# A change to a kernel

A Trainium2 kernel in raw Bass. Each change is traced through the code before it is run; then its result is given, and at the end why.

## The inputs

From the reference program:

~~~python
D_MODEL = 1024
BATCH = 1
SEQ = 256
DEPTH = 2
DEC_BATCH = 8
DEC_SEQ = 1
PAST_LEN = 2048
PAGE_SIZE = 128
POOL_WIDTH = D_MODEL // 2
LRU_WIDTH = D_MODEL - POOL_WIDTH
MIX_WIDTH = POOL_WIDTH + LRU_WIDTH
IN_WIDTH = POOL_WIDTH + 2 * LRU_WIDTH
POOL_WINDOWS = (2, 4, 8, 16)
N_POOL_GROUPS = len(POOL_WINDOWS)
POOL_GROUP_DIM = POOL_WIDTH // N_POOL_GROUPS
POOL_BUF = max(POOL_WINDOWS) - 1
N_LRU_HEADS = 8
LRU_HEAD_DIM = LRU_WIDTH // N_LRU_HEADS
CONV_WIDTH = 4
LRU_C = 8.0
D_FF = 128 * int(round(8 * D_MODEL / 3 / 128))
N_MOD = 9
ALPHA = (2 * DEPTH) ** 0.25
BETA = (8 * DEPTH) ** -0.25
LN_EPS = 1e-5
kernel_name = "hybrid_pool_rglru_macaron_deepnorm_step"
_drawn_inputs = setup_inputs
def setup_inputs(seed: int = 0) -> dict:
    key = jax.random.key(seed)
    ks = jax.random.split(key, 32)
    f32 = jnp.float32
    n = lambda k, s, sc: jax.random.normal(k, s, f32) * sc
    u = jax.random.uniform(ks[20], (DEPTH, LRU_WIDTH), f32, 0.9, 0.999)
    s = u ** (1.0 / LRU_C)
    lam = jnp.log(s) - jnp.log1p(-s)
    return {
        "x_prompt": n(ks[0], (BATCH, SEQ, D_MODEL), 1.0),
        "x_sample": n(ks[1], (DEC_BATCH, DEC_SEQ, D_MODEL), 1.0),
        "state_pool": n(ks[2], (DEPTH, DEC_BATCH, POOL_BUF, POOL_WIDTH), 1.0),
        "state_conv": n(ks[3], (DEPTH, DEC_BATCH, CONV_WIDTH - 1, LRU_WIDTH), 1.0),
        "state_rglru": n(ks[4], (DEPTH, DEC_BATCH, LRU_WIDTH), 0.5),
        "c_prompt": n(ks[5], (BATCH, D_MODEL), 1.0),
        "c_sample": n(ks[6], (DEC_BATCH, D_MODEL), 1.0),
        "w_ada": n(ks[7], (DEPTH, D_MODEL, N_MOD * D_MODEL), 0.1 * D_MODEL ** -0.5),
        "b_ada": n(ks[8], (DEPTH, N_MOD * D_MODEL), 0.01),
        "ffn1_wgu": n(ks[9], (DEPTH, D_MODEL, 2 * D_FF), D_MODEL ** -0.5),
        "ffn1_wdown": n(ks[10], (DEPTH, D_FF, D_MODEL), BETA * D_FF ** -0.5),
        "w_in": n(ks[11], (DEPTH, D_MODEL, IN_WIDTH), D_MODEL ** -0.5),
        "w_out": n(ks[12], (DEPTH, MIX_WIDTH, D_MODEL), BETA * MIX_WIDTH ** -0.5),
        "w_pool": n(ks[13], (DEPTH, N_POOL_GROUPS, POOL_GROUP_DIM, POOL_GROUP_DIM), POOL_GROUP_DIM ** -0.5),
        "pool_scale": 1.0 + n(ks[14], (DEPTH, POOL_WIDTH), 0.1),
        "conv_w": n(ks[15], (DEPTH, CONV_WIDTH, LRU_WIDTH), CONV_WIDTH ** -0.5),
        "conv_b": n(ks[16], (DEPTH, LRU_WIDTH), 0.01),
        "w_rg_a": n(ks[17], (DEPTH, N_LRU_HEADS, LRU_HEAD_DIM, LRU_HEAD_DIM), LRU_HEAD_DIM ** -0.5),
        "b_rg_a": n(ks[18], (DEPTH, LRU_WIDTH), 0.01),
        "w_rg_x": n(ks[19], (DEPTH, N_LRU_HEADS, LRU_HEAD_DIM, LRU_HEAD_DIM), LRU_HEAD_DIM ** -0.5),
        "b_rg_x": n(ks[21], (DEPTH, LRU_WIDTH), 0.01),
        "lru_lambda": lam,
        "ffn2_wgu": n(ks[22], (DEPTH, D_MODEL, 2 * D_FF), D_MODEL ** -0.5),
        "ffn2_wdown": n(ks[23], (DEPTH, D_FF, D_MODEL), BETA * D_FF ** -0.5),
        "ln_g": 1.0 + n(ks[24], (DEPTH, 3, D_MODEL), 0.02),
        "ln_b": n(ks[25], (DEPTH, 3, D_MODEL), 0.02),
    }
def setup_inputs(seed=0):
    import zlib
    import numpy as np
    out = dict(_drawn_inputs(seed))
    spreads = {}
    factors = {'b_rg_a': 26.194, 'b_rg_x': 8.0}
    for name, (base, spread) in spreads.items():
        noise = np.random.default_rng([zlib.crc32(name.encode()), seed]).standard_normal(out[name].shape)
        drawn = base * np.exp(spread * noise) if base else spread * noise
        out[name] = __import__('jax').numpy.asarray(drawn.astype(out[name].dtype))
    for name, factor in factors.items():
        out[name] = (out[name] * factor).astype(out[name].dtype)
    return out
~~~

## The kernel

This version passes the check below. Parts that the changes do not touch are left out, as marked.

~~~python
from contextlib import ExitStack
import concourse.bass as bass
from concourse import mybir
from concourse.alu_op_type import AluOpType as ALU
ACT = mybir.ActivationFunctionType
F32 = mybir.dt.float32
F32R = mybir.dt.float32r
AX_X = mybir.AxisListType.X
P = 128
SLOTS = 3
ADA_SLOTS = 4
WINDOWS = (2, 4, 8, 16)
VECTOR_STEPS = 176
class Own:
    def __init__(self, eng, sem):
        self.eng, self.sem, self.base, self.n = eng, sem, 0, 0
    def did(self, ins):
        ins.then_inc(self.sem, 1)
        self.n += 1
    def wait(self):
        self.eng.wait_ge(self.sem, self.base + self.n)
    def then(self, ins):
        self.did(ins)
        self.wait()
def trunk(nc: bass.Bass, x_prompt, x_sample, state_pool, state_conv, state_rglru, c_prompt, c_sample,
# ... lines 26 to 28 left out
    DEPTH, D, _ = w_in.shape
    TP = x_prompt.shape[1]
    B = x_sample.shape[0]
    T = TP + B
    DT = D // P
    FT = ffn1_wdown.shape[1] // P
    WT = pool_scale.shape[1] // P
    BUF = state_pool.shape[2]
    CW = conv_w.shape[1]
    NMOD = w_ada.shape[2] // D
    HD = w_rg_a.shape[2]
    C = 1 + B
    ALPHA = (2 * DEPTH) ** 0.25
    EPS = 1e-5 / ALPHA ** 2
    LRU_C = 8.0
    assert (TP, DT, FT, WT, CW, HD, BUF) == (256, 8, 21, 4, 4, 64, 15)
    UP_UNITS, DOWN_UNITS, IN_UNITS, OUT_UNITS = FT, 12, 6, 6
    UNITS = 2 * (UP_UNITS + DOWN_UNITS) + IN_UNITS + OUT_UNITS
    UP = (0, UP_UNITS + DOWN_UNITS + IN_UNITS + OUT_UNITS)
    DOWN = (UP[0] + UP_UNITS, UP[1] + UP_UNITS)
    IN = DOWN[0] + DOWN_UNITS
    OUT = IN + IN_UNITS
    ROUNDS = UNITS // SLOTS
    assert UNITS % SLOTS == 0
    OUT_PLAN = [(0, 2, 0), (2, 3, 0), (5, 3, 0), (5, 3, 1), (2, 3, 1), (0, 2, 1)]
    S1, SC1, G1, S2, SC2, G2, S3, SC3, G3 = range(NMOD)
    CHUNKS = 4
    HALVES = 2
    PIECES = 4
    N_PARAM = 17
    with ExitStack() as ctx:
        def sb(name, shape, dt=F32, c=ctx):
            return c.enter_context(nc.sbuf_tensor(name, shape, dt))
        def sem(name):
            return ctx.enter_context(nc.semaphore(name))
# ... lines 64 to 88 left out
            x_rows = sb("x_rows", [P, TP // P, D], c=c4)
            xs_rows = sb("xs_rows", [B, D], c=c4)
            c_rows = sb("c_rows", [C, D], c=c4)
            ys_rows = sb("ys_rows", [B, D], c=c4)
# ... lines 93 to 96 left out
        rstd = sb("rstd", [P, T])
# ... lines 98 to 103 left out
        ident = sb("ident", [P, P])
# ... lines 105 to 118 left out
        small = sb("small", [P, WT, B])
        h0 = sb("h0", [P, WT, B])
        wp = sb("wp", [P, WT, P])
        wg = sb("wg", [P, 2, WT, P])
        bank = [ctx.enter_context(nc.psum_tensor(f"bank{i}", [P, 512], F32)) for i in range(8)]
        ADA_PART = (6, 7)
        ADA_OUT = [(6, 6)] * NMOD
        ADA_OUT[S1], ADA_OUT[SC1] = (3, 3), (6, 5)
        MEAN, VAR = 4, 5
        GATE_BANKS = (4, 5, 0, 1, 4, 5, 0, 1)
        bias_mod = pT[:, 0:NMOD * DT].rearrange("p (v m) -> p v m", v=NMOD)
        ln_gT = pT[:, NMOD * DT:NMOD * DT + 3 * DT].rearrange("p (v m) -> p v m", v=3)
        ln_bT = pT[:, NMOD * DT + 3 * DT:NMOD * DT + 6 * DT].rearrange("p (v m) -> p v m", v=3)
        pscT, cbT, baT, bxT, lamT = (qT[:, WT * i:WT * (i + 1)] for i in (0, 5, 6, 7, 8))
        cwT = qT[:, WT:5 * WT].rearrange("p (k m) -> p k m", k=CW)
        c8, nc8 = sp[:, 0], sp[:, 1]
        x_landed = sem("x_landed")
        c_landed = sem("c_landed")
        param_landed = sem("param_landed")
# ... lines 138 to 140 left out
        y_stored = sem("y_stored")
# ... lines 142 to 166 left out
        normed = sem("normed")
        x_scaled = sem("x_scaled")
        x_ready = sem("x_ready")
        coef_ready = sem("coef_ready")
# ... lines 171 to 192 left out
        final_x = sem("final_x")
        fin_out = sem("fin_out")
        fin_read = sem("fin_read")
        lam_ready = sem("lam_ready")
        lam_exp = sem("lam_exp")
        vector_steps = sem("vector_steps")
# ... lines 199 to 206 left out
        def _(sync):
            with sync.Fori(0, DEPTH) as l:
                def slot_free(unit):
                    sync.wait_ge(lo_split, l * UNITS + unit + 1)
                def load_unit(unit, slot, halves):
                    slot_free(unit)
                    for dst, src in halves:
                        sync.dma_start(dst, src).then_inc(w_landed[slot], 16)
                def tiles(slot, c):
                    return raw[:, slot].rearrange("p (k c) -> p k c", c=c)
                def load_gate_up(f, tile, unit, slot):
                    half = raw[:, slot].rearrange("p (h k c) -> p h k c", h=2, c=P)
                    load_unit(unit, slot, [(half[:, h], gu_view[f][l, h, tile]) for h in range(2)])
                def load_down(f, pair, third, unit):
                    dst, src = tiles(third, 2 * P), down_view[f][l, third, pair]
                    load_unit(unit, third, [(dst[:, 0:4], src[:, 0:4]), (dst[:, 4:7], src[:, 4:7])])
                def load_ada(v, chunks=range(CHUNKS)):
                    for c in chunks:
                        sync.wait_ge(ada_used, l * (NMOD * CHUNKS) + (v * CHUNKS + c + 1))
                        sync.dma_start(ada_raw[:, c], ada_view[l, v, c // 2, c % 2]).then_inc(ada_landed[c], 16)
                def load_gate_ups(f, first, end=UP_UNITS // SLOTS):
                    with sync.Fori(first, end) as r:
                        for j in range(SLOTS):
                            load_gate_up(f, r * SLOTS + j, r * SLOTS + (UP[f] + j), j)
                def load_downs(f, first=0, end=DOWN_UNITS // SLOTS):
                    with sync.Fori(first, end) as pair:
                        for third in range(3):
                            load_down(f, pair, third, pair * SLOTS + (DOWN[f] + third))
# ... lines 235 to 259 left out
                              [(dst[:, 2 * k:2 * k + 2],
                                out_view[l, :, 4 * kh + 2 * k:4 * kh + 2 * k + 2, m * P:(m + n) * P])
                               for k in range(2)])
                load_ada(SC3, (2, 3))
                for j in range(SLOTS):
                    load_gate_up(1, j, UP[1] + j, j)
                load_ada(G3)
                load_gate_ups(1, 1)
                load_downs(1)
            sync.wait_ge(fin_read, DT)
            y_rows = z[:].rearrange("p m t -> p (m t)")[:, 0:2 * D].rearrange("p (a d) -> p a d", a=2)
            sync.dma_start(y_prompt.rearrange("o (a p) d -> p (o a) d", p=P), y_rows).then_inc(y_stored, 16)
            sync.dma_start(y_sample.rearrange("b o d -> (b o) d"), ys_rows[:]).then_inc(y_stored, 16)
            sync.wait_ge(y_stored, 32)
        @block.gpsimd
        def _(pool):
            pool.memset(ident[:], 0.0).then_inc(consts, 1)
            pool.memset(mean_w[:], 1.0 / D).then_inc(consts, 1)
            pool.memset(cT[:], 0.0).then_inc(consts, 1)
            pool.memset(eps[:], EPS).then_inc(consts, 1)
            pool.memset(wg[:], 0.0).then_inc(consts, 1)
            for g, w in enumerate(WINDOWS):
                pool.memset(inv_head[:, g, w - 1:16], 1.0 / w).then_inc(consts, 1)
                for t in range(w - 1):
                    pool.memset(inv_head[:, g, t:t + 1], 1.0 / (t + 1)).then_inc(consts, 1)
            n = 5 + WT + sum(w - 1 for w in WINDOWS)
            pool.wait_ge(consts, n)
            pool.affine_select(out=ident[:], in_=ident[:], compare_op=ALU.not_equal, fill=1.0, base=0,
                               pattern=[[-1, P]], channel_multiplier=1).then_inc(consts, 1)
            for k, (s, credit) in enumerate(((lo_split, SLOTS), (units_done, SLOTS), (gate_read, 3), (up_read, 3),
                                             (pair_read, 2), (ada_used, ADA_SLOTS), (part_ready, 2),
                                             (mod_read, 1), (h_ready, 1))):
                pool.memset(credits[:, k:k + 1], 0.0).then_inc(s, credit)
            with pool.Fori(0, DEPTH) as l:
                def load(dst, src):
                    pool.dma_start(dst, src).then_inc(param_landed, 16)
                lw = lambda a: a[l].rearrange("(r c) -> r c", c=P)
                nb, nl = NMOD * DT, 3 * DT
                load(p_rows[0:nb, :], lw(b_ada))
                load(p_rows[nb:nb + nl, :], ln_g[l].rearrange("i (r c) -> (i r) c", c=P))
                load(p_rows[nb + nl:nb + 2 * nl, :], ln_b[l].rearrange("i (r c) -> (i r) c", c=P))
                load(q_rows[0:WT, :], lw(pool_scale))
                load(q_rows[WT:5 * WT, :], conv_w[l].rearrange("k (r c) -> (k r) c", c=P))
                for i, a in ((5, conv_b), (6, b_rg_a), (7, b_rg_x), (8, lru_lambda)):
                    load(q_rows[i * WT:(i + 1) * WT, :], lw(a))
                load(s_rows[0:B * BUF, :], state_pool[l].rearrange("b t d -> (b t) d"))
                load(r_rows[0:B * (CW - 1), :], state_conv[l].rearrange("b t d -> (b t) d"))
                load(r_rows[24:24 + B, :], state_rglru[l])
                load(wp[:], w_pool[l].rearrange("g c d -> c g d"))
                for k, a in enumerate((w_rg_a, w_rg_x)):
                    for e in range(2):
                        heads = a[l].rearrange("(m e) i j -> e i m j", e=2)[e]
                        load(wg[HD * e:HD * (e + 1), k, :, HD * e:HD * (e + 1)], heads)
                pool.dma_start(pool_sample[l, :, 0:BUF - 1], state_pool[l, :, 1:BUF]).then_inc(stored, 16)
                pool.dma_start(conv_sample[l, :, 0:CW - 2], state_conv[l, :, 1:CW - 1]).then_inc(stored, 16)
                for i, (g, b) in enumerate(((last_ln[:, 0], last_ln[:, 1]), (ln_gT[:, 0], ln_bT[:, 0]),
                                            (ln_gT[:, 1], ln_bT[:, 1]))):
                    if i == 1:
                        pool.wait_ge(prep_read, l * 2 + 2)
                    wide = lambda a: a[:, m:m + 1].broadcast_to([P, T])
                    for m in range(DT):
                        pool.wait_ge(normed, l * (3 * DT) + (i * DT + m + 1))
                        pool.tensor_tensor(x[:, m], z[:, m], wide(g), ALU.mult).then_inc(x_scaled, 1)
                    for m in range(DT):
                        pool.wait_ge(x_scaled, l * (3 * DT) + (i * DT + m + 1))
                        pool.tensor_tensor(x[:, m], x[:, m], wide(b), ALU.add).then_inc(x_ready, 1)
                pool.wait_ge(rows_ready, (l + 1) * 3)
                for dst, a, b in ((pool_prompt[l, 0], 0, BUF), (pool_sample[l, :, BUF - 1], BUF, BUF + B),
                                  (conv_prompt[l, 0], 32, 32 + CW - 1),
                                  (conv_sample[l, :, CW - 2], 32 + CW - 1, 32 + CW - 1 + B),
                                  (h_prompt[l], 64, 65), (h_sample[l], 65, 65 + B)):
                    pool.dma_start(dst, s_rows[a:b, :]).then_inc(stored, 16)
                pool.wait_ge(stored, (l + 1) * (8 * 16))
        @block.tensor
        def _(pe):
            def transpose_rows(out, rows):
                return pe.transpose(out, rows, ident[0:rows.shape[0], 0:rows.shape[0]])
# ... lines 337 to 351 left out
            def layer(l):
                def unit_ready(unit):
                    pe.wait_ge(lo_split, l * UNITS + unit + (1 + SLOTS))
                def product(out, hi, lo, r_hi, r_lo, start, stop, done=None):
                    pe.matmul(out, hi, r_hi, start=start, stop=False)
                    pe.matmul(out, hi, r_lo, start=False, stop=False)
                    mm = pe.matmul(out, lo, r_hi, start=False, stop=stop)
                    if stop and done is not None:
                        mm.then_inc(done, 1)
                    return mm
                def weight(slot, i):
                    return w_hi[:, slot, i * P:(i + 1) * P], w_lo[:, slot, i * P:(i + 1) * P]
                def ada_part(v, h):
                    if h == 0 and v != SC1:
                        pe.wait_ge(mod_read, l * NMOD + (v + 1))
                    pe.wait_ge(part_ready, l * (NMOD * HALVES) + (v * HALVES + h + 1))
                    for k in range(DT):
                        c = 2 * h + k // 4
                        if k % 4 == 0:
                            pe.wait_ge(ada_landed[c], (l * NMOD + (v + 1)) * 16)
                        for g in range(4):
                            mm = pe.matmul(bank[ADA_PART[h]][32 * g:32 * g + 32, 0:P], cT[:, k, :],
                                           ada_raw[:, c, k % 4, g * P:(g + 1) * P], start=k == 0, stop=k == DT - 1,
                                           tile_position=(0, 32 * g))
                        if k % 4 == 3:
                            mm.then_inc(ada_used, 1)
                def ada_turn(v, h):
                    pe.wait_ge(part_ready, l * (NMOD * HALVES) + (v * HALVES + h + 3))
                    mm = pe.transpose(bank[ADA_OUT[v][h]][:, (h + 1) * P:(h + 2) * P], part[:, h], ident[:])
                    if h:
                        mm.then_inc(mod_out, 1)
                    elif v == SC1:
                        mm.then_inc(half_out, 1)
                def ada_rest(v):
                    ada_part(v, 1)
                    ada_turn(v, 0)
                    ada_turn(v, 1)
                def ada(v):
                    ada_part(v, 0)
                    ada_rest(v)
                def mean(i):
                    pe.wait_ge(sums_ready, l * 3 + (i + 1))
                    pe.matmul(bank[MEAN][:, 0:T], mean_w[:], zsum[:], start=True, stop=True).then_inc(stat_out, 1)
                def variance(i):
                    for m in range(DT):
                        if m % 2 == 0:
                            pe.wait_ge(squared, l * (3 * DT // 2) + (i * DT // 2 + m // 2 + 1))
                        mm = pe.matmul(bank[VAR][:, 0:T], mean_w[:], sq[:, m], start=m == 0, stop=m == DT - 1)
                    mm.then_inc(stat_out, 1)
                def norm_beside(i, v, after):
                    ada_part(v, 0)
                    mean(i)
                    ada_rest(v)
                    variance(i)
                    ada_part(after, 0)
                def inputs_ready(first, k):
                    pe.wait_ge(m_ready, l * (3 * DT + 2) + (first + k + 1))
                def down_pair(f, pair, gate):
                    for third in range(3):
                        unit_ready(DOWN[f] + 3 * pair + third)
                        pe.wait_ge(h_ready, l * (2 * FT) + (f * FT + 7 * (third + 1) + 1))
                        if third == 0:
                            pe.wait_ge(up_read, l * (2 * FT) + (f * FT + FT - 2 + min(pair, 1) + 3))
                            pe.wait_ge(pair_read, l * 8 + (f * 4 + pair + 1))
                        for i in range(2):
                            for k in range(7):
                                mm = product(bank[2 * (pair % 2) + i][:, 0:T], *weight(third, 2 * k + i),
                                             h_hi[:, 7 * third + k], h_lo[:, 7 * third + k],
                                             third == 0 and k == 0, third == 2 and k == 6)
                        mm.then_inc(units_done, 1)
                        if pair == 0 and third == 0:
                            ada_turn(gate, 0)
                            ada_turn(gate, 1)
                def feed_forward(f, vectors):
                    with pe.Fori(0, UP_UNITS // SLOTS) as r:
                        for j in range(SLOTS):
                            if j == 0 and f == 0:
                                pe.wait_ge(prep_read, l * 2 + 2)
                            if j == 1 and f == 1:
                                pe.wait_ge(rows_ready, l * 3 + 3)
                            unit_ready(r * SLOTS + (UP[f] + j))
                            turn = l * (2 * FT) + r * SLOTS + (f * FT + j + 1)
                            pe.wait_ge(gate_read, turn)
                            if j == 0:
                                pe.wait_ge(up_read, turn)
                                for k in range(DT):
                                    inputs_ready(f * (2 * DT + 2), k)
                                    product(bank[2 * j][:, 0:T], *weight(j, k), m_hi[:, k], m_lo[:, k],
                                            k == 0, k == DT - 1, gate_done)
                                    product(bank[2 * j + 1][:, 0:T], *weight(j, DT + k), m_hi[:, k], m_lo[:, k],
                                            k == 0, k == DT - 1, units_done)
                                continue
                            for k in range(DT):
                                product(bank[2 * j][:, 0:T], *weight(j, k), m_hi[:, k], m_lo[:, k],
                                        k == 0, k == DT - 1, gate_done)
                            pe.wait_ge(up_read, turn)
                            for k in range(DT):
                                product(bank[2 * j + 1][:, 0:T], *weight(j, DT + k), m_hi[:, k], m_lo[:, k],
                                        k == 0, k == DT - 1, units_done)
                    if f == 0:
                        ada_part(vectors[0], 0)
                    ada_part(vectors[0], 1)
                    for pair in range(4):
                        down_pair(f, pair, vectors[0])
                        if pair == 1 and len(vectors) > 1:
                            ada(vectors[1])
# ... lines 458 to 471 left out
                def recurrence_gates():
                    pe.wait_ge(xc_ready, l + 1)
                    pe.wait_ge(in_read, l * 4 + 4)
                    for i, b in enumerate(GATE_BANKS):
                        if i >= 4:
                            pe.wait_ge(sig_done, l * (2 * WT) + i - 3)
                        pe.matmul(bank[b][:, 0:T], wg[:, i // WT, i % WT, :], xc[:, i % WT, :],
                                  start=True, stop=True).then_inc(gate_mm, 1)
                for u in range(IN_UNITS):
                    if u == 4:
                        ada_rest(G2)
                    if u == 5:
                        recurrence_gates()
                        pe.wait_ge(sig_done, l * (2 * WT) + 6)
                    unit_ready(IN + u)
                    if u == 3:
                        pe.wait_ge(in_read, l * 4 + 1)
                    steps = [(i, k) for i in range(2) for k in range(DT)]
                    if u == 0:
                        steps.sort(key=lambda step: step[1])
# ... lines 492 to 519 left out
                def turn_rows():
                    for b, src, a, n in ((2, up, TP, BUF + B), (3, ul, TP, CW - 1 + B), (4, hs, TP - 1, 1 + B)):
                        for m in range(WT):
                            t = pe.transpose(bank[b][0:n, m * P:(m + 1) * P], src[:, m, a:a + n], ident[:])
                        t.then_inc(rows_out, 1)
                pe.wait_ge(out_read, l * 3 + 1)
                norm_beside(1, SC3, G3)
                turn_rows()
                feed_forward(1, [G3])
                mean(2)
                variance(2)
            with pe.Fori(0, DEPTH) as l:
                layer(l)
            for m in range(DT):
                pe.wait_ge(final_x, m + 1)
                b = bank[m % 2]
                if m >= 2:
                    pe.wait_ge(fin_read, m - 1)
                for a in range(TP // P):
                    pe.transpose(b[:, a * P:(a + 1) * P], x[:, m, a * P:(a + 1) * P], ident[:])
                pe.transpose(b[0:B, TP:TP + P], x[:, m, TP:T], ident[:]).then_inc(fin_out, 1)
        @block.scalar
        def _(act):
            act.dma_start(c_rows[0:1, :], c_prompt).then_inc(c_landed, 16)
            act.dma_start(c_rows[1:C, :], c_sample).then_inc(c_landed, 16)
            act.dma_start(xs_rows[:], x_sample.rearrange("b o d -> (b o) d")).then_inc(x_landed, 16)
            act.dma_start(x_rows[:], x_prompt.rearrange("o (a p) d -> p (o a) d", p=P)).then_inc(x_landed, 16)
            act.wait_ge(c_landed, 32)
            act.activation(c_rows[:], c_rows[:], ACT.Silu).then_inc(c_silu, 1)
            def layer(l):
                def split(unit, rounds, slot):
                    act.wait_ge(w_landed[slot], (l * ROUNDS + rounds + 1) * 32)
                    act.wait_ge(units_done, l * UNITS + unit + 1)
                    act.activation(w_hi[:, slot], raw[:, slot], ACT.Copy).then_inc(hi_split, 1)
                def split_at(unit):
                    split(unit, unit // SLOTS, unit % SLOTS)
                def ada_copy(v, halves=(0, 1)):
                    for h in halves:
                        act.wait_ge(ada_used, l * (NMOD * CHUNKS) + (v * CHUNKS + 2 * h + 2 + ADA_SLOTS))
                        act.activation(part[:, h], bank[ADA_PART[h]][:, 0:P], ACT.Copy).then_inc(part_ready, 1)
                def norm(i, v):
                    act.activation(spare[:], eps[:], ACT.Sqrt)
                    if v is not None:
                        ada_copy(v, (0,))
                    for g in range(DT // 2):
                        act.wait_ge(centred, l * (3 * DT // 2) + (i * DT // 2 + g + 1))
                        act.activation(sq[:, 2 * g:2 * g + 2], z[:, 2 * g:2 * g + 2], ACT.Square).then_inc(squared, 1)
                    if v is not None:
                        ada_copy(v, (1,))
                    act.wait_ge(stat_out, l * 6 + (2 * i + 2))
                    act.activation(rstd[:], bank[VAR][:, 0:T], ACT.Sqrt, bias=eps[:]).then_inc(std_ready, 1)
                def modulate(i, piece, m0=0, n=DT):
                    def full(m):
                        act.wait_ge(normed, l * (3 * DT) + (i * DT + m + 1))
                        act.activation(sq[:, m, 0:TP], z[:, m, 0:TP], ACT.Identity, scale=coef[:, 0, m, 0:1],
                                       bias=coef[:, 1, m, 0:1]).then_inc(m_full, 1)
                    def high(m):
                        act.wait_ge(m_full, l * (3 * DT) + (i * DT + m + 1))
                        act.activation(m_hi[:, m], sq[:, m], ACT.Copy).then_inc(m_hi_done, 1)
                    act.wait_ge(coef_ready, l * PIECES + (piece + 1))
                    full(m0)
                    act.wait_ge(sample_full, l * PIECES + (piece + 1))
                    high(m0)
                    full(m0 + 1)
                    for m in range(m0 + 2, m0 + n):
                        full(m)
                        high(m - 1)
                    high(m0 + n - 1)
                def feed_forward(f, vectors):
                    with act.Fori(0, UP_UNITS // SLOTS) as r:
                        for j in range(SLOTS):
                            n = UP[f] + j + 2
                            split(r * SLOTS + n, r + n // SLOTS, n % SLOTS)
                            turn = l * (2 * FT) + r * SLOTS + (f * FT + j + 1)
                            act.wait_ge(gate_done, turn)
                            act.activation(gate_act[:], bank[2 * j][:, 0:T], ACT.Silu).then_inc(gate_read, 1)
                            act.wait_ge(up_read, turn + 3)
                            act.activation(h_hi[:, r * SLOTS + j], h_full[:], ACT.Copy).then_inc(h_hi_done, 1)
                    ada_copy(vectors[0])
                    for i in range(DOWN_UNITS - (2 if f else 0)):
                        split_at(DOWN[f] + i + 2)
                        if i == 1 and f == 0:
                            act.wait_ge(lam_ready, l + 1)
                            act.activation(sp[:, 4], sp[:, 3], ACT.Exp).then_inc(lam_exp, 1)
                        if i == 5 and len(vectors) > 1:
                            ada_copy(vectors[1])
                split_at(0)
                ada_copy(S1)
                ada_copy(SC1, (0,))
                modulate(0, 0, 0, 4)
                ada_copy(SC1, (1,))
                modulate(0, 1, 4, 4)
                split_at(1)
                feed_forward(0, [G1, S2])
                norm(0, SC2)
                modulate(1, 2)
                for i in range(IN_UNITS):
                    if i == 4:
                        ada_copy(G2)
                    if i < 5:
                        split_at(IN + i + 2)
                    if i >= 4:
                        act.wait_ge(x_ready, l * (3 * DT) + 2 * DT)
                        act.wait_ge(units_done, l * UNITS + IN + i + 1 + SLOTS)
                        for j in range(2):
                            o = act.activation(z[:, WT + 2 * (i - 4) + j], bank[2 * (i % 3) + j][:, 0:T],
                                               ACT.Copy)
                        o.then_inc(gates_read, 1)
                    if i == 4:
                        for n, gb in enumerate(GATE_BANKS):
# ... lines 630 to 632 left out
                            act.activation(dst[:, m], bank[gb][:, 0:T], ACT.Sigmoid,
                                           bias=b[:, m:m + 1]).then_inc(sig_done, 1)
                        act.wait_ge(sig_done, (l + 1) * (2 * WT))
                        for m in range(WT):
# ... lines 637 to 645 left out
                act.wait_ge(ypool_done, (l + 1) * WT)
                act.activation(m_hi[:, 0:WT], z[:, 0:WT], ACT.Copy).then_inc(m_hi_done, 1)
                split_at(OUT + 1)
                ada_copy(S3, (0,))
                act.wait_ge(ratio_ready, l + 1)
                act.activation(rg[:], tt[:], ACT.Sqrt).then_inc(root_done, 1)
                ada_copy(S3, (1,))
                act.wait_ge(gates_read, l * 2 + 2)
                act.activation(z[:, WT:], z[:, WT:], ACT.Gelu_apprx_tanh).then_inc(gelu_done, 1)
                act.wait_ge(ylru_done, l + 1)
                act.activation(m_hi[:, WT:], z[:, WT:], ACT.Copy).then_inc(m_hi_done, 1)
                for i in range(OUT_UNITS):
                    split_at(OUT + i + 2)
                norm(1, SC3)
                modulate(2, 3)
                feed_forward(1, [G3])
                norm(2, None)
            with act.Fori(0, DEPTH) as l:
                layer(l)
        @block.vector
        def _(dve):
            own = Own(dve, vector_steps)
            n_consts = 6 + WT + sum(w - 1 for w in WINDOWS)
            dve.wait_ge(consts, n_consts)
            own.did(dve.memset(last_ln[:, 0], 1.0))
            own.did(dve.memset(last_ln[:, 1], 0.0))
            dve.wait_ge(init_out, 1)
            dve.tensor_copy(cT[:, :, 0:C], bank[0][:, 0:DT * C].rearrange("p (m c) -> p m c", c=C))\
               .then_inc(init_read, 1)
            for m in range(DT):
                dve.wait_ge(init_out, 2 + m)
                dve.tensor_copy(z[:, m], bank[1 + m % 4][:, 0:T]).then_inc(normed, 1)
            prologue = own.n
            def layer(l):
                own.base, own.n = l * VECTOR_STEPS + prologue, 0
                def split(unit, slot):
                    dve.wait_ge(hi_split, l * UNITS + unit + 1)
                    dve.tensor_tensor(w_lo[:, slot], raw[:, slot], w_hi[:, slot].bitcast(F32), ALU.subtract)\
                       .then_inc(lo_split, 1)
                def half_turned(v, h):
                    return bank[ADA_OUT[v][h]][:, (h + 1) * P:(h + 2) * P]\
                        .rearrange("p (m c) -> p m c", c=32)[:, :, 0:C]
                def bias(v, m0, n):
                    return bias_mod[:, v, m0:m0 + n].unsqueeze(2).broadcast_to([P, n, C])
                def finish_vector(v):
                    dve.wait_ge(mod_out, l * NMOD + (v + 1))
                    if v == SC1:
                        dve.tensor_tensor(mod[:, v, 4:8], half_turned(v, 1), bias(v, 4, 4), ALU.add).then_inc(mod_read, 1)
                    else:
                        both = bank[ADA_OUT[v][0]][:, P:3 * P].rearrange("p (m c) -> p m c", c=32)[:, :, 0:C]
                        dve.tensor_tensor(mod[:, v], both, bias(v, 0, DT), ALU.add).then_inc(mod_read, 1)
                    if v in (G1, G2, G3):
                        factor = (1.0 if v == G2 else 0.5) / ALPHA
                        dve.wait_ge(mod_read, l * NMOD + (v + 2))
                        own.did(dve.tensor_scalar(mod[:, v], mod[:, v], factor, factor, ALU.mult, ALU.add))
                def coefficients(shift, scale, g, b, m0=0, n=DT):
                    own.wait()
                    t = slice(m0, m0 + n)
                    g, b = (a[:, t].unsqueeze(2).broadcast_to([P, n, C]) for a in (g, b))
                    own.then(dve.tensor_tensor(coef[:, 1, t], mod[:, scale, t], b, ALU.mult))
                    own.did(dve.tensor_tensor(coef[:, 1, t], coef[:, 1, t], mod[:, shift, t], ALU.add))
                    dve.tensor_tensor(coef[:, 0, t], mod[:, scale, t], g, ALU.mult).then_inc(coef_ready, 1)
                def modulate_samples(piece, m0=0, n=DT):
                    t = slice(m0, m0 + n)
                    dve.wait_ge(coef_ready, l * PIECES + (piece + 1))
                    own.then(dve.tensor_tensor(sq[:, t, TP:T], z[:, t, TP:T], coef[:, 0, t, 1:C], ALU.mult))
                    dve.tensor_tensor(sq[:, t, TP:T], sq[:, t, TP:T], coef[:, 1, t, 1:C], ALU.add)\
                       .then_inc(sample_full, 1)
                def split_input(i, m0=0, n=DT):
                    for m in range(m0, m0 + n):
                        dve.wait_ge(m_hi_done, l * (3 * DT + 2) + (m + 1 + (0, DT, 2 * DT + 2)[i]))
                        dve.tensor_tensor(m_lo[:, m], sq[:, m], m_hi[:, m].bitcast(F32), ALU.subtract)\
                           .then_inc(m_ready, 1)
                def residual(tiles, gate, read, first, last):
                    own.wait()
                    for m, b in tiles:
                        dve.wait_ge(x_ready, l * (3 * DT) + ({G1: 0, G2: DT, G3: 2 * DT}[gate] + m + 1))
                        own.did(dve.scalar_tensor_tensor(z[:, m, 0:TP], bank[b][:, 0:TP], mod[:, gate, m, 0:1],
                                                         x[:, m, 0:TP], ALU.mult, ALU.add))
# ... lines 725 to 732 left out
                    for m, _ in tiles:
# ... lines 734 to 737 left out
                        else:
                            dve.tensor_tensor(zsum[:], zsum[:], z[:, m], ALU.add).then_inc(sums_ready, 1)
                def norm(i, shift=None, scale=None, units=()):
                    dve.wait_ge(stat_out, l * 6 + (2 * i + 1))
                    for g in range(DT // 2):
                        a = 2 * g
                        dve.tensor_tensor(z[:, a:a + 2], z[:, a:a + 2],
                                          bank[MEAN][:, 0:T].unsqueeze(1).broadcast_to([P, 2, T]),
                                          ALU.subtract).then_inc(centred, 1)
                    for unit in units:
                        split(unit, unit % SLOTS)
                    if scale is not None:
                        finish_vector(scale)
                        dve.wait_ge(mod_read, l * NMOD + (scale + 2))
                        coefficients(shift, scale, ln_gT[:, i], ln_bT[:, i])
                    dve.wait_ge(centred, (l * 3 + (i + 1)) * (DT // 2))
                    dve.wait_ge(std_ready, l * 3 + (i + 1))
                    own.did(dve.reciprocal(rstd[:], rstd[:]))
                    own.wait()
                    own.then(dve.tensor_tensor(z[:, :, TP:T], z[:, :, TP:T],
                                               rstd[:, TP:T].unsqueeze(1).broadcast_to([P, DT, B]), ALU.mult))
                    for m in range(DT):
                        dve.tensor_tensor(z[:, m, 0:TP], z[:, m, 0:TP], rstd[:, 0:TP], ALU.mult).then_inc(normed, 1)
                        if m == 1 and scale is not None:
                            modulate_samples(i + 2)
                def negative_lambda():
                    own.did(dve.tensor_scalar(sp[:, 2], lamT, -1.0, None, ALU.mult))
                    own.wait()
                    dve.tensor_tensor(sp[:, 3], sp[:, 2], lamT, ALU.min).then_inc(lam_ready, 1)
                    dve.wait_ge(lam_ready, l + 1)
                def softplus():
                    own.did(dve.tensor_scalar(sp[:, 2], sp[:, 2], 0.0, None, ALU.max))
                    dve.wait_ge(lam_exp, l + 1)
                    e, zz, z2, p = sp[:, 4], sp[:, 5], sp[:, 6], sp[:, 7]
# ... lines 772 to 782 left out
                def feed_forward(f, gate, between):
                    with dve.Fori(0, UP_UNITS // SLOTS) as r:
                        for j in range(SLOTS):
                            n = UP[f] + j + 2
                            split(r * SLOTS + n, n % SLOTS)
                            turn = l * (2 * FT) + r * SLOTS + (f * FT + j + 1)
                            dve.wait_ge(units_done, l * UNITS + r * SLOTS + (UP[f] + j + 1 + SLOTS))
                            dve.wait_ge(gate_read, turn + 3)
                            dve.wait_ge(h_ready, turn)
                            dve.tensor_tensor(h_full[:], gate_act[:], bank[2 * j + 1][:, 0:T], ALU.mult)\
                               .then_inc(up_read, 1)
                            dve.wait_ge(h_hi_done, turn)
                            dve.tensor_tensor(h_lo[:, r * SLOTS + j], h_full[:],
                                              h_hi[:, r * SLOTS + j].bitcast(F32), ALU.subtract)\
                               .then_inc(h_ready, 1)
                    for i in range(DOWN_UNITS):
                        n = DOWN[f] + i + 2
                        if n < UNITS and i < DOWN_UNITS - 1:
                            split(n, n % SLOTS)
                        if i == 0 and f == 0:
                            negative_lambda()
                        if i == 1:
                            finish_vector(between[0])
                        if i == 3 and f == 0:
                            softplus()
                        if i == 5 and len(between) > 1:
                            finish_vector(between[1])
                        if i % 3 == 2:
                            pair = i // 3
                            dve.wait_ge(units_done, l * UNITS + (DOWN[f] + i + 1 + SLOTS))
                            residual([(2 * pair + i, 2 * (pair % 2) + i) for i in range(2)], gate,
                                     (pair_read, l * 8 + (f * 4 + pair + 1 + 2)), 0, DT - 1)
# ... lines 815 to 871 left out
                def window_sums():
                    own.wait()
                    dve.wait_ge(in_read, l * 4 + 2)
                    own.then(dve.tensor_tensor(win_a[:, :, 1:TP + BUF], up[:, :, 1:TP + BUF], up[:, :, 0:TP + BUF - 1],
                                               ALU.add))
                    for g, (dst, src) in ((1, (win_b, win_a)), (2, (win_a, win_b)), (3, (win_b, win_a))):
                        w = WINDOWS[g]
                        own.then(dve.tensor_tensor(dst[:, g:WT, w - 1:TP + BUF], src[:, g:WT, w - 1:TP + BUF],
                                                   src[:, g:WT, w // 2 - 1:TP + BUF - w // 2], ALU.add))
# ... lines 881 to 918 left out
                own.then(dve.tensor_tensor(rg[:], av[:], av[:], ALU.mult))
                dve.scalar_tensor_tensor(tt[:], rg[:], 1.0, tt[:], ALU.add, ALU.mult).then_inc(ratio_ready, 1)
                own.did(dve.tensor_tensor(hs[:, :, TP:T], av[:, :, TP:T], h0[:], ALU.mult))
                dve.wait_ge(m_hi_done, l * (3 * DT + 2) + (2 * DT + 1))
# ... lines 923 to 926 left out
                own.then(dve.tensor_tensor(ig[:], ig[:], rg[:], ALU.mult))
                for m in range(WT):
                    own.did(dve.tensor_tensor_scan(hs[:, m, 0:TP], av[:, m, 0:TP], ig[:, m, 0:TP], 0.0,
                                                   ALU.mult, ALU.add))
                own.then(dve.tensor_tensor(hs[:, :, TP:T], hs[:, :, TP:T], ig[:, :, TP:T], ALU.add))
                own.wait()
                finish_vector(S3)
                dve.wait_ge(gelu_done, l + 1)
                dve.tensor_tensor(z[:, WT:], z[:, WT:], hs[:], ALU.mult).then_inc(ylru_done, 1)
                dve.wait_ge(m_hi_done, l * (3 * DT + 2) + (2 * DT + 2))
                dve.tensor_tensor(m_lo[:, WT:], z[:, WT:], m_hi[:, WT:].bitcast(F32), ALU.subtract)\
                   .then_inc(m_ready, 1)
                for i, (m0, n, kh) in enumerate(OUT_PLAN):
                    if i < OUT_UNITS - 2:
                        split(OUT + i + 2, (OUT + i + 2) % SLOTS)
                    if kh:
                        dve.wait_ge(units_done, l * UNITS + (OUT + i + 1 + SLOTS))
                        residual([(m, m) for m in range(m0, m0 + n)], G2, (out_read, l * 3 + (i - 2)), 5, 1)
                def turn_rows():
                    for i, (b, n) in enumerate(((2, BUF + B), (3, CW - 1 + B), (4, 1 + B))):
                        dve.wait_ge(rows_out, l * 3 + i + 1)
                        dve.tensor_copy(s_rows[32 * i:32 * i + n, :], bank[b][0:n, :]).then_inc(rows_ready, 1)
                norm(1, S3, SC3, [UP[1], UP[1] + 1])
                split_input(2)
                turn_rows()
                feed_forward(1, G3, [G3])
                norm(2)
                assert own.n == VECTOR_STEPS, own.n
            with dve.Fori(0, DEPTH) as l:
                layer(l)
            for m in range(DT):
                dve.wait_ge(normed, DEPTH * (3 * DT) + m + 1)
                dve.tensor_scalar(x[:, m], z[:, m], ln_gT[:, 2, m:m + 1], ln_bT[:, 2, m:m + 1], ALU.mult, ALU.add)\
                   .then_inc(final_x, 1)
            y_rows = z[:].rearrange("p m t -> p (m t)")[:, 0:2 * D].rearrange("p (a d) -> p a d", a=2)
            dve.wait_ge(final_x, DT)
            for m in range(DT):
                dve.wait_ge(fin_out, m + 1)
                dve.tensor_copy(y_rows[:, :, m * P:(m + 1) * P], bank[m % 2][:, 0:TP].rearrange("p (a d) -> p a d", a=2))
                dve.tensor_copy(ys_rows[:, m * P:(m + 1) * P], bank[m % 2][0:B, TP:TP + P]).then_inc(fin_read, 1)
_INS = ['x_prompt', 'x_sample', 'state_pool', 'state_conv', 'state_rglru', 'c_prompt', 'c_sample', 'w_ada', 'b_ada',
        'ffn1_wgu', 'ffn1_wdown', 'w_in', 'w_out', 'w_pool', 'pool_scale', 'conv_w', 'conv_b', 'w_rg_a', 'b_rg_a',
        'w_rg_x', 'b_rg_x', 'lru_lambda', 'ffn2_wgu', 'ffn2_wdown', 'ln_g', 'ln_b']
def kernel(**inputs):
    import numpy as _np
    import concourse.bacc as _bacc
    from concourse import mybir as _mybir
    from concourse.bass_utils import run_bass_kernel_spmd as _run
    depth, decs, buf, width = inputs['state_pool'].shape
# ... lines 976 to 981 left out
    for name in _INS:
        a = _np.ascontiguousarray(inputs[name])
        arrays[f"in_{name}_dram"] = a
        args.append(nc.dram_tensor(f"in_{name}_dram", a.shape, _mybir.dt.from_np(a.dtype), kind="ExternalInput").ap())
    for i, shape in enumerate(outs):
        args.append(nc.dram_tensor(f"out_{i}_dram", shape, _mybir.dt.float32, kind="ExternalOutput").ap())
# ... lines 988 to 991 left out
~~~

## The check

Each version is built for the chip and then run in the instruction-level simulator with its race detector on. The run must end, and the outputs must be finite and agree with the reference within bounds. A version can fail by a data race, a semaphore race, a deadlock, NaN or inf, wrong values, a read of memory that it has not written, or a refusal by the build. The simulator fills memory that was never written with NaN and refuses most reads of bytes that still belong to an earlier tile. The race detector takes semaphore waits and drains, with what follows from them, as order. Queue order serves between TensorE's matmuls and transposes, except in the row-tile case below; on another engine it does not order a compute instruction's write after an earlier compute instruction's read, whatever the distance. It also counts as data races, when nothing orders them, two engines on one PSUM bank and 32-partition quadrant, reads included; two matmuls from different row tiles of one tiling mode into one bank and quadrant; and two Pool instructions in which different Q7 cores both read or both write the same 16 partitions, the cores being counted from each operand's start partition. A wait on an engine's compute instruction covers its earlier compute instructions. Most reads of SBUF or PSUM bytes last written under another tensor's name are refused, padding included.

## Change 1, to the kernel above

~~~diff
--- before.py
+++ after.py
@@ -125,6 +125,7 @@
         ADA_OUT = [(6, 6)] * NMOD
         ADA_OUT[S1], ADA_OUT[SC1] = (3, 3), (6, 5)
         MEAN, VAR = 4, 5
+        FIN_BANKS = 8
         GATE_BANKS = (4, 5, 0, 1, 4, 5, 0, 1)
         bias_mod = pT[:, 0:NMOD * DT].rearrange("p (v m) -> p v m", v=NMOD)
         ln_gT = pT[:, NMOD * DT:NMOD * DT + 3 * DT].rearrange("p (v m) -> p v m", v=3)
@@ -404,6 +405,11 @@
                     ada_rest(v)
                     variance(i)
                     ada_part(after, 0)
+                    if i == 0:
+                        ada_part(after, 1)
+                def keep_warm(n):
+                    for _ in range(n):
+                        pe.matmul(bank[ADA_PART[1]][:, 0:P], ident[:], ident[:], start=True, stop=True)
                 def inputs_ready(first, k):
                     pe.wait_ge(m_ready, l * (3 * DT + 2) + (first + k + 1))
                 def down_pair(f, pair, gate):
@@ -478,8 +484,9 @@
                         pe.matmul(bank[b][:, 0:T], wg[:, i // WT, i % WT, :], xc[:, i % WT, :],
                                   start=True, stop=True).then_inc(gate_mm, 1)
                 for u in range(IN_UNITS):
-                    if u == 4:
-                        ada_rest(G2)
+                    if u == 1:
+                        ada_turn(G2, 0)
+                        ada_turn(G2, 1)
                     if u == 5:
                         recurrence_gates()
                         pe.wait_ge(sig_done, l * (2 * WT) + 6)
@@ -526,15 +533,17 @@
                 norm_beside(1, SC3, G3)
                 turn_rows()
                 feed_forward(1, [G3])
+                keep_warm(8)
                 mean(2)
+                keep_warm(6)
                 variance(2)
             with pe.Fori(0, DEPTH) as l:
                 layer(l)
             for m in range(DT):
                 pe.wait_ge(final_x, m + 1)
-                b = bank[m % 2]
-                if m >= 2:
-                    pe.wait_ge(fin_read, m - 1)
+                b = bank[m % FIN_BANKS]
+                if m >= FIN_BANKS:
+                    pe.wait_ge(fin_read, m - FIN_BANKS + 1)
                 for a in range(TP // P):
                     pe.transpose(b[:, a * P:(a + 1) * P], x[:, m, a * P:(a + 1) * P], ident[:])
                 pe.transpose(b[0:B, TP:TP + P], x[:, m, TP:T], ident[:]).then_inc(fin_out, 1)
@@ -614,7 +623,7 @@
                 norm(0, SC2)
                 modulate(1, 2)
                 for i in range(IN_UNITS):
-                    if i == 4:
+                    if i == 1:
                         ada_copy(G2)
                     if i < 5:
                         split_at(IN + i + 2)
@@ -652,9 +661,10 @@
                 ada_copy(S3, (1,))
                 act.wait_ge(gates_read, l * 2 + 2)
                 act.activation(z[:, WT:], z[:, WT:], ACT.Gelu_apprx_tanh).then_inc(gelu_done, 1)
+                split_at(OUT + 2)
                 act.wait_ge(ylru_done, l + 1)
                 act.activation(m_hi[:, WT:], z[:, WT:], ACT.Copy).then_inc(m_hi_done, 1)
-                for i in range(OUT_UNITS):
+                for i in range(1, OUT_UNITS):
                     split_at(OUT + i + 2)
                 norm(1, SC3)
                 modulate(2, 3)
@@ -662,6 +672,10 @@
                 norm(2, None)
             with act.Fori(0, DEPTH) as l:
                 layer(l)
+            for m in range(DT):
+                act.wait_ge(normed, DEPTH * (3 * DT) + m + 1)
+                act.activation(x[:, m], z[:, m], ACT.Identity, scale=ln_gT[:, 2, m:m + 1],
+                               bias=ln_bT[:, 2, m:m + 1]).then_inc(final_x, 1)
         @block.vector
         def _(dve):
             own = Own(dve, vector_steps)
@@ -754,12 +768,18 @@
                     dve.wait_ge(std_ready, l * 3 + (i + 1))
                     own.did(dve.reciprocal(rstd[:], rstd[:]))
                     own.wait()
-                    own.then(dve.tensor_tensor(z[:, :, TP:T], z[:, :, TP:T],
-                                               rstd[:, TP:T].unsqueeze(1).broadcast_to([P, DT, B]), ALU.mult))
                     for m in range(DT):
-                        dve.tensor_tensor(z[:, m, 0:TP], z[:, m, 0:TP], rstd[:, 0:TP], ALU.mult).then_inc(normed, 1)
-                        if m == 1 and scale is not None:
-                            modulate_samples(i + 2)
+                        o = dve.tensor_tensor(z[:, m, 0:TP], z[:, m, 0:TP], rstd[:, 0:TP], ALU.mult)
+                        if m == 0:
+                            own.did(o)
+                            dve.tensor_tensor(z[:, :, TP:T], z[:, :, TP:T],
+                                              rstd[:, TP:T].unsqueeze(1).broadcast_to([P, DT, B]), ALU.mult)\
+                               .then_inc(normed, 1)
+                            if scale is not None:
+                                dve.wait_ge(normed, l * (3 * DT) + (i * DT + 1))
+                                modulate_samples(i + 2)
+                        else:
+                            o.then_inc(normed, 1)
                 def negative_lambda():
                     own.did(dve.tensor_scalar(sp[:, 2], lamT, -1.0, None, ALU.mult))
                     own.wait()
@@ -933,11 +953,12 @@
                 finish_vector(S3)
                 dve.wait_ge(gelu_done, l + 1)
                 dve.tensor_tensor(z[:, WT:], z[:, WT:], hs[:], ALU.mult).then_inc(ylru_done, 1)
+                split(OUT + 2, (OUT + 2) % SLOTS)
                 dve.wait_ge(m_hi_done, l * (3 * DT + 2) + (2 * DT + 2))
                 dve.tensor_tensor(m_lo[:, WT:], z[:, WT:], m_hi[:, WT:].bitcast(F32), ALU.subtract)\
                    .then_inc(m_ready, 1)
                 for i, (m0, n, kh) in enumerate(OUT_PLAN):
-                    if i < OUT_UNITS - 2:
+                    if 0 < i < OUT_UNITS - 2:
                         split(OUT + i + 2, (OUT + i + 2) % SLOTS)
                     if kh:
                         dve.wait_ge(units_done, l * UNITS + (OUT + i + 1 + SLOTS))
@@ -954,16 +975,12 @@
                 assert own.n == VECTOR_STEPS, own.n
             with dve.Fori(0, DEPTH) as l:
                 layer(l)
-            for m in range(DT):
-                dve.wait_ge(normed, DEPTH * (3 * DT) + m + 1)
-                dve.tensor_scalar(x[:, m], z[:, m], ln_gT[:, 2, m:m + 1], ln_bT[:, 2, m:m + 1], ALU.mult, ALU.add)\
-                   .then_inc(final_x, 1)
             y_rows = z[:].rearrange("p m t -> p (m t)")[:, 0:2 * D].rearrange("p (a d) -> p a d", a=2)
             dve.wait_ge(final_x, DT)
             for m in range(DT):
                 dve.wait_ge(fin_out, m + 1)
-                dve.tensor_copy(y_rows[:, :, m * P:(m + 1) * P], bank[m % 2][:, 0:TP].rearrange("p (a d) -> p a d", a=2))
-                dve.tensor_copy(ys_rows[:, m * P:(m + 1) * P], bank[m % 2][0:B, TP:TP + P]).then_inc(fin_read, 1)
+                dve.tensor_copy(y_rows[:, :, m * P:(m + 1) * P], bank[m % FIN_BANKS][:, 0:TP].rearrange("p (a d) -> p a d", a=2))
+                dve.tensor_copy(ys_rows[:, m * P:(m + 1) * P], bank[m % FIN_BANKS][0:B, TP:TP + P]).then_inc(fin_read, 1)
 _INS = ['x_prompt', 'x_sample', 'state_pool', 'state_conv', 'state_rglru', 'c_prompt', 'c_sample', 'w_ada', 'b_ada',
         'ffn1_wgu', 'ffn1_wdown', 'w_in', 'w_out', 'w_pool', 'pool_scale', 'conv_w', 'conv_b', 'w_rg_a', 'b_rg_a',
         'w_rg_x', 'b_rg_x', 'lru_lambda', 'ffn2_wgu', 'ffn2_wdown', 'ln_g', 'ln_b']
~~~

### Trace

1. The diff in order.
 - `FIN_BANKS = 8`: a constant.
 - `norm_beside`: `ada_part(after, 1)` when i == 0, so G2's second half goes into bank 7 early; it touches `part_ready`, `ada_landed` and `ada_used`.
 - `keep_warm(n)`: full-array matmuls of `ident` into bank 7, columns 0:128.
 - PE input loop: `ada_rest(G2)` at u == 4 becomes two `ada_turn` calls at u == 1 (bank 6, columns 128:384).
 - PE tail: `keep_warm(8)` and `keep_warm(6)` around `mean(2)`; the final transposes use eight banks.
 - ACT: `ada_copy(G2)` moves from i == 4 to i == 1; `split_at(OUT + 2)` moves ahead of the `ylru_done` wait.
 - ACT tail: the final affine now writes `x` and increments `final_x`; the DVE loop that did so is removed.
 - DVE `norm`: prompt tile 0 goes first, then the sample columns of `z`, with `normed` on the sample instruction and a new wait before `modulate_samples`.
 - DVE: `split(OUT + 2)` moves earlier, and the final copies read eight banks.

2. G2's second half. `ada_part(G2, 1)` with v = 5, h = 1 waits for `part_ready` >= 18l + 12. At l = 0 the 2 credits and ten copies (S1 to SC2) make 12. ACT's `ada_copy(v, (1,))` for SC2 follows the squares, and PE issues `variance` before the new part, so no cycle is seen there. Chunks 2 and 3 of G2 must land; the lines of sync that load G2 are left out, so their place is not judged.

3. The turns at u == 1. `ada_turn(G2, 0)` waits for `part_ready` >= 13 and `ada_turn(G2, 1)` for 14. ACT's `ada_copy(G2)` stands before `split_at(IN + 3)`, and before it come only `split_at(IN + 2)` and work that needs earlier units. Does PE write bank 6 while ACT reads its columns 0:128? The half-0 copy is the thirteenth count, so the wait closes it. The previous DVE reader, `finish_vector(SC2)`, is behind the `mod_read` wait of `ada_part(G2, 0)`.

4. `keep_warm` on bank 7. The last ACT reader is `ada_copy(G3)`, half 1. PE has passed `ada_turn(G3, 1)` in the first down pair, whose wait is 16 + 1 + 3 = 20, that is 2 credits plus all 18 copies. The bank is free. Both operands are `ident`, written by Pool and used by PE long before. Later writers of the bank are PE itself, from row tile 0.

5. Final transposes. Bank m takes tile m for m = 0..7, so `m >= FIN_BANKS` is never true and no bank is reused. Could DVE or ACT still read banks 4 or 5? PE waits for `final_x`; ACT waits for `normed`, which DVE raises after centring from bank 4 and after `std_ready`, which follows ACT's read of bank 5. Closed. The residual reads of banks 0 to 3 precede those `normed` increments on DVE.

6. ACT's final affine. It reads `z[:, m]` after `normed` >= 48 + m + 1. DVE overwrites `z` as `y_rows` only after `dve.wait_ge(final_x, DT)`, so all eight ACT reads are over. The earlier readers of `x`, the G3 residuals, precede `normed`.

7. OUT + 2. ACT issues Gelu, then `split_at(OUT + 2)`, then waits for `ylru_done`. DVE issues the `ylru_done` instruction first and `split(OUT + 2)` after, so neither side waits on the other in a cycle. The unit's ACT wait, `units_done` >= OUT + 3 with 3 credits, means unit IN + 5 is done. The loop `for i in range(1, OUT_UNITS)` and `0 < i` omit exactly the moved split, so each unit is split once.

8. `norm`, own counter. The removed `own.then` counted 1, and `own.did(o)` counts 1, so `VECTOR_STEPS` is unchanged. Tile 0 and the sample product both read `rstd` after `own.wait()` on the reciprocal. Closed. A consumer at `normed` for m = 0 is served by the sample instruction, whose completion covers `o` before it.

9. The new wait: does `dve.wait_ge(normed, l * (3 * DT) + (i * DT + 1))` cover the sample product just issued? Numbers for `normed`: the prologue's `tensor_copy(z[:, m], ...).then_inc(normed, 1)` adds 8. At l = 0, norm(0) therefore raises it from 8 to 16, norm(1) from 16 to 24 and norm(2) from 24 to 32. This agrees with `modulate(1, 2)`, which after norm(0) waits for 8 + m + 1, and with the final wait for 49 to 56.
 The sample product of norm(0) makes the value 9, but the new wait asks for 1. For norm(1) it makes 17 and the wait asks for 9. At l = 1, norm(0): 33 against 25. Each wait is 8 short and is already met by the preceding norm or the prologue.

10. Does anything else order it? `modulate_samples` first waits for `coef_ready` >= piece + 1, raised by `coefficients`, which DVE issued before the reciprocal; that covers earlier work only. Its `own.then` on the first product waits after that product, not before. The last `own.wait()` before was on the reciprocal. So `sq = z[:, t, TP:T] * coef` reads the sample columns that the immediately preceding DVE instruction writes, with no wait on that writer. The removed `own.then` on the sample product had been that wait.

11. Does the Vector queue close it? The Trainium skill's VectorE page says that its DRAIN does not make a same-engine read-after-write safe and measured stale tails without a semaphore. The check takes waits and drains, with what follows from them, as order; between compute instructions queue order serves only for TensorE's matmuls and transposes, except in the row-tile case. The pair is unordered on every schedule, since the met wait adds no edge to the writer.

12. Forecast. The unordered read of `z[:, :, TP:T]` in layer 0's norm(0) is certain and comes before PE's early G2 part or the OUT hunk could matter. On a chip stale samples could give wrong values; in the check the race should be reported. The remaining hunks close on the printed lines, apart from the unseen G2 load order. A data race is the forecast.

Verdict before the run: it fails with a data race (chance of passing: 4 in 100).

### Result

The version failed with a data race.

~~~text
RaceCondition: Single-core race (core 0)
READ(z) without proper synchronization with prior op WRITE(z) which is DVE instruction #184, but this READ is only synchronized with DVE instructions through #182.
Prior Instruction I-5773 : DVE TensorTensor out=[dt.float32@z_set+256:[[2112, 128], [264, 8], [1, 8]]] in=[dt.float32@z_set+256:[[2112, 128], [264, 8], [1, 8]], dt.float32@rstd_set+256:[[264, 128], [0, 8], [1, 8]]] op=AluOpType.mult  update:S[normed]++1
Current Instruction I-5778 : DVE TensorTensor wait:S[coef_ready]>=R[DVE_tmp_5775] out=[dt.float32@sq_set+256:[[2112, 128], [264, 8], [1, 8]]] in=[dt.float32@z_set+256:[[2112, 128], [264, 8], [1, 8]], dt.float32@coef_set+1:[[144, 128], [9, 8], [1, 8]]] op=AluOpType.mult  update:S[vector_steps]++1
~~~

## Trying a fix

Steps 9 and 10 found this fault: `S[normed]++1` marks DVE #184 as the sample product, and the `coef_ready` wait with `out` in `sq` marks the first product of `modulate_samples`. Order ends at #182, fitting the reciprocal. The wait's target needs another `DT`.

~~~diff
--- before.py
+++ after.py
@@ -777,5 +777,5 @@
                                .then_inc(normed, 1)
                             if scale is not None:
-                                dve.wait_ge(normed, l * (3 * DT) + (i * DT + 1))
+                                dve.wait_ge(normed, l * (3 * DT) + ((i + 1) * DT + 1))
                                 modulate_samples(i + 2)
                         else:
~~~

In layer 0 the wait now asks for 9 in `norm(0)` and 17 in `norm(1)`; layer 1 asks for 33 and 41. The sample product just issued reaches each value, so no deadlock arises and the read is ordered. `vector_steps` keeps its count, and ACT's consumers already use this numbering. The main risk is a second fault that this one hid, chiefly in the early G2 part, whose loads are left out; the other hunks appear ordered. Chance of passing: 88 in 100.

The patched version passed the check.

The run confirms that the raised threshold closes the race and that the early G2 part with its loads ends without a deadlock; the patched version was not run on a chip. The patch cures the fault: the wait now needs the sample product's own count, the order that the removed `own.then` gave. It gives up no part of the change, and no other printed place needs mending. No run tested a hunk alone.

## Why change 1 failed

The deciding rule, that queue order on this engine is no order, comes from the check's text: a read after a write needs a drain, or a wait that cannot be met before the write has completed; a wait on a later compute instruction of the writer's engine also serves. Before the change, `own.then` on the sample product was that wait. The Trainium skill's VectorE page agrees for a chip. Here the reader follows the writer directly, so a chip could take stale samples (not run).

The trace in hindsight. The forecast was right, and steps 9 and 10 decided it. Step 2 left the loading of G2's chunks open, because those lines are left out; the patched version keeps the early `ada_part(after, 1)` and passed, so in the run the loads come in time. The trace named no second fault, and none showed.

To carry over. When a wait is replaced by one on a shared counter, add up what earlier code, such as a prologue, already put into it, and check that the threshold cannot be reached before the intended producer has completed.
